# Finer-grained hand-offs at the two ends of the kernel: the first weight tile and its products, and the final residual, its squares and the output transposes

A Trainium2 kernel in raw Bass, reviewed for correctness before it was run.

## The reference

~~~python
import math
import jax, jax.numpy as jnp
from jax import lax
import numpy as np
D_MODEL = 1024
BATCH = 1
SEQ = 512
DEPTH = 2
N_MEM = 256
EPS = 1e-6
MLA_HEADS = 8
MLA_Q_RANK = 384
MLA_KV_RANK = 256
MLA_NOPE = 64
MLA_ROPE = 32
MLA_V = 64
ROPE_BASE = 10000.0
Q_BLOCK = 128
HG_HEADS = 4
HG_KEY = 128
HG_VAL = 128
HG_CHUNK = 64
HG_KW = HG_HEADS * HG_KEY
HG_VW = HG_HEADS * HG_VAL
GM_GROUPS = 4
GM_GROUP_CH = 128
GM_CHUNK = 128
GM_WIDTH = GM_GROUPS * GM_GROUP_CH
X_HEADS = 4
X_HEAD_DIM = D_MODEL // X_HEADS
D_FF = -(-8 * D_MODEL // (3 * 256)) * 256
IN_SIZES = (MLA_Q_RANK, MLA_KV_RANK, MLA_ROPE,
            HG_KW, HG_KW, HG_VW, HG_VW,
            2 * GM_WIDTH,
            3 * D_MODEL)
IN_WIDTH = sum(IN_SIZES)
kernel_name = "hybrid_mla_hgrn2_gmlp_block"
def rms_norm(x, g):
    xf = x.astype(jnp.float32)
    y = xf * lax.rsqrt(jnp.mean(xf * xf, axis=-1, keepdims=True) + EPS)
    return (y * g.astype(jnp.float32)).astype(x.dtype)
def layer_norm(x, g, b):
    xf = x.astype(jnp.float32)
    mu = jnp.mean(xf, axis=-1, keepdims=True)
    var = jnp.mean(jnp.square(xf - mu), axis=-1, keepdims=True)
    y = (xf - mu) * lax.rsqrt(var + EPS)
    return (y * g.astype(jnp.float32) + b.astype(jnp.float32)).astype(x.dtype)
def split_sizes(z, sizes):
    out, start = [], 0
    for s in sizes:
        out.append(z[..., start:start + s])
        start += s
    return out
def apply_rope(x, cos, sin):
    xf = x.astype(jnp.float32)
    x1, x2 = jnp.split(xf, 2, axis=-1)
    y = jnp.concatenate([x1 * cos - x2 * sin, x1 * sin + x2 * cos], axis=-1)
    return y.astype(x.dtype)
def mla(c_q, c_kv, k_r, q_norm, w_uq, kv_norm, w_ukv, cos, sin):
    B, S, _ = c_q.shape
    q = (rms_norm(c_q, q_norm) @ w_uq).reshape(B, S, MLA_HEADS, MLA_NOPE + MLA_ROPE)
    q_nope, q_rope = q[..., :MLA_NOPE], q[..., MLA_NOPE:]
    q_rope = apply_rope(q_rope, cos[:, :, None, :], sin[:, :, None, :])
    kv = (rms_norm(c_kv, kv_norm) @ w_ukv).reshape(B, S, MLA_HEADS, MLA_NOPE + MLA_V)
    k_nope, v = kv[..., :MLA_NOPE], kv[..., MLA_NOPE:]
    k_rope = apply_rope(k_r, cos, sin)
    q = jnp.concatenate([q_nope, q_rope], axis=-1)
    k = jnp.concatenate([k_nope, jnp.broadcast_to(k_rope[:, :, None, :], (B, S, MLA_HEADS, MLA_ROPE))], axis=-1)
    scale = (MLA_NOPE + MLA_ROPE) ** -0.5
    nb = S // Q_BLOCK
    q_blocks = q.reshape(B, nb, Q_BLOCK, MLA_HEADS, MLA_NOPE + MLA_ROPE).transpose(1, 0, 2, 3, 4)
    key_idx = jnp.arange(S)
    def block(args):
        qb, bi = args
        s = jnp.einsum('bqhd,bkhd->bhqk', qb, k).astype(jnp.float32) * scale
        q_idx = bi * Q_BLOCK + jnp.arange(Q_BLOCK)
        mask = key_idx[None, :] <= q_idx[:, None]
        s = jnp.where(mask[None, None], s, jnp.finfo(jnp.float32).min)
        p = jax.nn.softmax(s, axis=-1).astype(v.dtype)
        return jnp.einsum('bhqk,bkhd->bqhd', p, v)
    o = lax.map(block, (q_blocks, jnp.arange(nb)))
    return o.transpose(1, 0, 2, 3, 4).reshape(B, S, MLA_HEADS * MLA_V)
def hgrn2(q_in, f_in, i_in, g_in, lb, head_norm):
    B, S, _ = q_in.shape
    dt = q_in.dtype
    f32 = jnp.float32
    lb = lb.reshape(HG_HEADS, HG_KEY).astype(f32)
    fr = f_in.reshape(B, S, HG_HEADS, HG_KEY).astype(f32)
    log_f = jnp.logaddexp(jnp.log(lb), jnp.log1p(-lb) + jax.nn.log_sigmoid(fr))
    k = (1.0 - lb) * jax.nn.sigmoid(-fr)
    q = jax.nn.silu(q_in.astype(f32)).reshape(B, S, HG_HEADS, HG_KEY)
    v = i_in.astype(f32).reshape(B, S, HG_HEADS, HG_VAL)
    nc = S // HG_CHUNK
    def to_chunks(t, d):
        return t.reshape(B, nc, HG_CHUNK, HG_HEADS, d).transpose(1, 0, 3, 2, 4)
    causal = jnp.tril(jnp.ones((HG_CHUNK, HG_CHUNK), dtype=bool))
    def step(state, xs):
        qc, kc, vc, lfc = xs
        b = jnp.cumsum(lfc, axis=2)
        o_inter = jnp.einsum('bhck,bhkv->bhcv', qc * jnp.exp(b), state)
        diff = b[:, :, :, None, :] - b[:, :, None, :, :]
        decay = jnp.exp(jnp.where(causal[None, None, :, :, None], diff, -jnp.inf))
        attn = jnp.einsum('bhtk,bhtsk,bhsk->bhts', qc, decay, kc)
        o = o_inter + jnp.einsum('bhts,bhsv->bhtv', attn, vc)
        b_last = b[:, :, -1:, :]
        new_state = jnp.exp(b_last[:, :, 0, :])[..., None] * state + \
            jnp.einsum('bhsk,bhsv->bhkv', kc * jnp.exp(b_last - b), vc)
        return new_state, o
    state0 = jnp.zeros((B, HG_HEADS, HG_KEY, HG_VAL), f32)
    _, o = lax.scan(step, state0, (to_chunks(q, HG_KEY), to_chunks(k, HG_KEY),
                                   to_chunks(v, HG_VAL), to_chunks(log_f, HG_KEY)))
    o = o.transpose(1, 0, 3, 2, 4).reshape(B, S, HG_HEADS, HG_VAL)
    g = g_in.astype(f32).reshape(B, S, HG_HEADS, HG_VAL)
    o = rms_norm(o, head_norm) * jax.nn.silu(g)
    return o.reshape(B, S, HG_VW).astype(dt)
def gmlp(uv_in, ln_g, ln_b, w_s, b_s):
    B, S, _ = uv_in.shape
    u, v = jnp.split(jax.nn.gelu(uv_in, approximate=False), 2, axis=-1)
    v = layer_norm(v, ln_g, ln_b)
    nc = S // GM_CHUNK
    v = v.reshape(B, nc, GM_CHUNK, GM_GROUPS, GM_GROUP_CH)
    w = w_s * jnp.tril(jnp.ones((GM_CHUNK, GM_CHUNK), w_s.dtype))[None]
    mixed = jnp.einsum('gts,bnsgc->bntgc', w, v) + b_s.T[None, None, :, :, None]
    return u * mixed.reshape(B, S, GM_WIDTH)
def cross_attn(h, m, w_q, w_kv, w_o):
    B, S, _ = h.shape
    q = (h @ w_q).reshape(B, S, X_HEADS, X_HEAD_DIM)
    kv = (m @ w_kv).reshape(B, m.shape[1], 2, X_HEADS, X_HEAD_DIM)
    k, v = kv[:, :, 0], kv[:, :, 1]
    s = jnp.einsum('bqhd,bkhd->bhqk', q, k).astype(jnp.float32) * (X_HEAD_DIM ** -0.5)
    p = jax.nn.softmax(s, axis=-1).astype(v.dtype)
    o = jnp.einsum('bhqk,bkhd->bqhd', p, v).reshape(B, S, D_MODEL)
    return o @ w_o
def setup_inputs(seed: int = 0) -> dict:
    key = jax.random.key(seed)
    ks = iter(jax.random.split(key, 40))
    f32 = jnp.float32
    def w(shape, fan_in):
        return jax.random.normal(next(ks), shape, f32) * fan_in ** -0.5
    def gain(shape):
        return 1.0 + 0.05 * jax.random.normal(next(ks), shape, f32)
    L = DEPTH
    x = jax.random.normal(next(ks), (BATCH, SEQ, D_MODEL), f32)
    mem = jax.random.normal(next(ks), (BATCH, N_MEM, D_MODEL), f32)
    offset = jax.random.randint(next(ks), (BATCH, 1), 0, 1024, dtype=jnp.int32)
    positions = offset + jnp.arange(SEQ, dtype=jnp.int32)[None, :]
    return {
        "x": x, "mem": mem, "positions": positions,
        "mix_norm": gain((L, D_MODEL)),
        "w_in": w((L, D_MODEL, IN_WIDTH), D_MODEL),
        "mla_q_norm": gain((L, MLA_Q_RANK)),
        "mla_w_uq": w((L, MLA_Q_RANK, MLA_HEADS * (MLA_NOPE + MLA_ROPE)), MLA_Q_RANK),
        "mla_kv_norm": gain((L, MLA_KV_RANK)),
        "mla_w_ukv": w((L, MLA_KV_RANK, MLA_HEADS * (MLA_NOPE + MLA_V)), MLA_KV_RANK),
        "hg_lower_bounds": 0.5 * jax.random.normal(next(ks), (L, HG_KW), f32),
        "hg_head_norm": gain((L, HG_VAL)),
        "gm_ln_g": gain((L, GM_WIDTH)),
        "gm_ln_b": 0.02 * jax.random.normal(next(ks), (L, GM_WIDTH), f32),
        "gm_w_s": w((L, GM_GROUPS, GM_CHUNK, GM_CHUNK), GM_CHUNK),
        "gm_b_s": 1.0 + 0.02 * jax.random.normal(next(ks), (L, GM_GROUPS, GM_CHUNK), f32),
        "w_branch_a": w((L, MLA_HEADS * MLA_V, D_MODEL), MLA_HEADS * MLA_V),
        "w_branch_b": w((L, HG_VW, D_MODEL), HG_VW),
        "w_branch_c": w((L, GM_WIDTH, D_MODEL), GM_WIDTH),
        "w_mix_out": w((L, D_MODEL, D_MODEL), D_MODEL),
        "xa_norm": gain((L, D_MODEL)),
        "mem_norm": gain((L, D_MODEL)),
        "xa_w_q": w((L, D_MODEL, D_MODEL), D_MODEL),
        "xa_w_kv": w((L, D_MODEL, 2 * D_MODEL), D_MODEL),
        "xa_w_o": w((L, D_MODEL, D_MODEL), D_MODEL),
        "ffn_norm": gain((L, D_MODEL)),
        "ffn_w_in": w((L, D_MODEL, 2 * D_FF), D_MODEL),
        "ffn_w_out": w((L, D_FF, D_MODEL), D_FF),
        "final_norm": gain((D_MODEL,)),
    }
def reference(x, mem, positions, mix_norm, w_in, mla_q_norm, mla_w_uq, mla_kv_norm, mla_w_ukv,
              hg_lower_bounds, hg_head_norm, gm_ln_g, gm_ln_b, gm_w_s, gm_b_s,
              w_branch_a, w_branch_b, w_branch_c, w_mix_out,
              xa_norm, mem_norm, xa_w_q, xa_w_kv, xa_w_o,
              ffn_norm, ffn_w_in, ffn_w_out, final_norm):
    inv_freq = ROPE_BASE ** (-jnp.arange(0, MLA_ROPE, 2, dtype=jnp.float32) / MLA_ROPE)
    ang = positions.astype(jnp.float32)[..., None] * inv_freq
    cos, sin = jnp.cos(ang), jnp.sin(ang)
    gamma = jax.nn.softmax(hg_lower_bounds.astype(jnp.float32), axis=0)
    cums = jnp.cumsum(gamma, axis=0)
    lower_bounds = cums - cums[0:1]
    for l in range(DEPTH):
        h = rms_norm(x, mix_norm[l])
        z = h @ w_in[l]
        c_q, c_kv, k_r, hq, hf, hi, hg, guv, gates = split_sizes(z, IN_SIZES)
        y_a = mla(c_q, c_kv, k_r, mla_q_norm[l], mla_w_uq[l], mla_kv_norm[l], mla_w_ukv[l], cos, sin) @ w_branch_a[l]
        y_b = hgrn2(hq, hf, hi, hg, lower_bounds[l], hg_head_norm[l]) @ w_branch_b[l]
        y_c = gmlp(guv, gm_ln_g[l], gm_ln_b[l], gm_w_s[l], gm_b_s[l]) @ w_branch_c[l]
        g_a, g_b, g_c = jnp.split(jax.nn.sigmoid(gates), 3, axis=-1)
        x = x + (g_a * y_a + g_b * y_b + g_c * y_c) @ w_mix_out[l]
        h = rms_norm(x, xa_norm[l])
        m = rms_norm(mem, mem_norm[l])
        x = x + cross_attn(h, m, xa_w_q[l], xa_w_kv[l], xa_w_o[l])
        h = rms_norm(x, ffn_norm[l])
        gt, up = jnp.split(h @ ffn_w_in[l], 2, axis=-1)
        x = x + (jax.nn.silu(gt) * up) @ ffn_w_out[l]
    return rms_norm(x, final_norm)
_drawn_inputs = setup_inputs
def setup_inputs(seed=0):
    import zlib
    import numpy as np
    out = dict(_drawn_inputs(seed))
    spreads = {}
    factors = {'mla_q_norm': 8.0,
     'mla_kv_norm': 6.441,
     'hg_lower_bounds': 12.187,
     'gm_ln_g': 3.35,
     'gm_ln_b': 8.0,
     'gm_b_s': 6.175,
     'xa_norm': 8.0,
     'mem_norm': 5.479}
    for name, (base, spread) in spreads.items():
        noise = np.random.default_rng([zlib.crc32(name.encode()), seed]).standard_normal(out[name].shape)
        drawn = base * np.exp(spread * noise) if base else spread * noise
        out[name] = __import__('jax').numpy.asarray(drawn.astype(out[name].dtype))
    for name, factor in factors.items():
        out[name] = (out[name] * factor).astype(out[name].dtype)
    return out
~~~

## The kernel before

This version passed the check below.

Parts that the change does not touch are left out, as marked.

~~~python
from contextlib import ExitStack
import numpy as np
import concourse.bass as bass
from concourse import mybir
F32 = mybir.dt.float32
F32R = mybir.dt.float32r
BF16 = mybir.dt.bfloat16
I32 = mybir.dt.int32
ALU = mybir.AluOpType
ACT = mybir.ActivationFunctionType
AX = mybir.AxisListType
P = 128
DM, T, L, NM = 1024, 512, 2, 256
EPS = 1e-6
KT = DM // P
TT = T // P
QR, KVR, NOPE, ROPE, VD, HA = 384, 256, 64, 32, 64, 8
HG, CH = 4, 32
NCH = T // CH
XH, XD = 4, 256
FF = 2816
FT = FF // P
O_CQ, O_CKV = 0, QR
O_KR = O_CKV + KVR
O_HQ = O_KR + ROPE
O_HF, O_HI, O_HG = O_HQ + 512, O_HQ + 1024, O_HQ + 1536
O_GU = O_HQ + 2048
O_GV = O_GU + 512
O_GATE = O_GV + 512
NEG = -1e30
VECS = [("mix_norm", 8, L), ("final_norm", 8, 1), ("xa_norm", 8, L), ("mem_norm", 8, L), ("ffn_norm", 8, L), ("mla_q_norm", 3, L),
        ("mla_kv_norm", 2, L), ("hg_head_norm", 1, L), ("gm_ln_g", 4, L), ("gm_ln_b", 4, L),
        ("hg_lower_bounds", 4, L)]
VROW, VCUR, VN = {}, {}, {}
# ... lines 35 to 39 left out
VROWS, VCOLS = _r, _c
LEVELS = [16, 8, 4, 2, 1]
NL = len(LEVELS)
CUM, SUF = NL, NL + 1
C_ID, C_TRI, C_IDB, C_NEGB, C_SEG = 0, P, 2 * P, 5 * P // 2, 3 * P
C_MASK = C_SEG
C_FREQ = C_MASK + (NL + 1) * CH
CCOLS = C_FREQ + 2
TABLES = 4
# ... lines 49 to 65 left out
PART_OF = [(3,), (0, 1), (2,)]
PARTS = 3 * HA // 4
# ... lines 68 to 104 left out
PLAN = plan()
READERS_PLAN = list(PLAN)
# ... lines 107 to 109 left out
UNITS = [s[1:] for s in PLAN if s[0] == "u"]
UNIT_AT = {s: n for n, s in enumerate(UNITS)}
NU = len(UNITS)
FO_KT = [8, 8, 6]
GATES = [u for u in UNITS if u[0][:5] == "gate_"]
GATE_AT = {u: i for i, u in enumerate(GATES)}
Y_OF = [("y_" + u[0][-1], u[1]) for u in GATES]
NS, NR = 4, 3
LEFT_OUT = UNIT_AT[("y_b", 3)]
PLACE = [n + (n >= LEFT_OUT) for n in range(NU)]
# ... lines 120 to 122 left out
TOKEN_MAJOR = ("gv", "hi")
PRODUCTS = {"qn": 2, "qr": 2, "kn": 4, "v": TT}
TRANSFERS = {"qn": QR // P, "qr": QR // P, "kn": KVR // P, "v": KVR // P}
# ... lines 126 to 143 left out
def build(nc, a, out, known):
# ... lines 145 to 148 left out
    with ExitStack() as ctx:
        sems = {}
        def sem(name):
            if name not in sems:
                sems[name] = ctx.enter_context(nc.semaphore(name))
# ... lines 154 to 184 left out
        TILE = 2048
# ... lines 186 to 215 left out
        RA, RB, RC = B0 + 8, B0 + 16, B0 + 24
# ... lines 217 to 225 left out
        W = RC + 8
# ... lines 227 to 299 left out
        PS = ctx.enter_context(nc.psum_tensor("PS", [P, 8, 512], F32))
        X_BANK = [0, 1, 6, 0, 1, 7, 6, 0]
# ... lines 302 to 317 left out
        X_BY = ["scalar", "vector"] * (KT // 2)
# ... lines 319 to 360 left out
        def transfers(n):
            return TRANSFERS.get(UNITS[n][0], 1)
        def weights_of(n, t, slots, b=0):
            kt, m = shape_of(*UNITS[n])
            t = t[:, PLACE[n] % slots, :]
# ... lines 366 to 374 left out
        def _(sp):
# ... lines 376 to 379 left out
            for l in each_layer("sync"):
                for n, (name, j) in enumerate(UNITS):
                    kt, m = shape_of(name, j)
                    sp.wait_ge(*low_done(l, user(PLACE[n] - NR)))
                    if (name, j) == ("cq", 0) or name in ("qn", "qr", "kn", "v"):
                        sp.sem_inc(sem("cq_slot_free"), 1)
# ... lines 386 to 423 left out
            sp.dma_start(*stored(TT - 1, 512, DM)).then_inc(sem("out_stored"), 16)
        def raw_in(l, n):
            s = PLACE[n] % NR
            same = [q for q in range(NU) if PLACE[q] % NR == s]
            return sem(f"raw_in{s}"), l * 16 * sum(map(transfers, same)) + 16 * sum(transfers(q) for q in same if q <= n)
        @block.gpsimd
        def _(pool):
            starts("gpsimd")
            nc.gpsimd.memset(ones[:], 1.0).then_inc(*did("gpsimd", "ones_set"))
            ends("gpsimd")
        @block.tensor
        def _(pe):
# ... lines 436 to 461 left out
            def sum_of_squares(l, o, *step):
                pe.wait_ge(*after(l, "sum_lo", *step))
                nc.tensor.matmul(o, onesR[:], sumH[:], start=True, stop=False)
                nc.tensor.matmul(o, onesR[:], sumL[:], start=False, stop=True).then_inc(*did("tensor", *step))
            pe.wait_ge(*after(None, "ones_set"))
            busy(9)
            pe.wait_ge(sem("ident_in"), 16)
            def x_transposed(kt, b):
                if kt % 2 == 0:
                    pe.wait_ge(sem(f"x_in{kt // 2}"), 16)
                for i in range(TT):
                    last = nc.tensor.transpose(PS[:, b, i * P:(i + 1) * P], xin[:, i, kt * P:(kt + 1) * P], ident[:])
                last.then_inc(sem("x_turned"), 1)
            x_transposed(0, X_BANK[0])
            pe.wait_ge(sem("vectors_in"), 16)
            nc.tensor.transpose(PS[:, 6, 0:VROWS], rows[0:VROWS, :], ident[0:VROWS, 0:VROWS]).then_inc(sem("vectors_turned"), 1)
            x_transposed(1, X_BANK[1])
            busy(8)
            BEGUN = {"xo": KT // 2, "y_a": 2}
            def unit(l, name, j, begin=False):
                n = UNIT_AT[(name, j)]
                s = PLACE[n] % NS
                kts, m = shape_of(name, j)
                first = l == 0 and (name, j) == UNITS[0]
                if first:
                    pe.wait_ge(*high_done(l, n))
                else:
                    pe.wait_ge(*low_done(l, n))
                def product(o, xh, xl, first=True, last=True, key=None, k0=0, ks=None):
                    for k in ks or range(kts):
                        if key:
                            pe.wait_ge(*after(l, *key(k)))
                        w0, w1 = wH[:, s, k * m:(k + 1) * m], wL[:, s, k * m:(k + 1) * m]
                        nc.tensor.matmul(o, w0, xh(k0 + k), start=(first and k == 0), stop=False)
                        nc.tensor.matmul(o, w0, xl(k0 + k), start=False, stop=False)
                        ins = nc.tensor.matmul(o, w1, xh(k0 + k), start=False, stop=(last and k == kts - 1))
                    return ins
                def in_two(xh, xl, key):
                    if begin:
                        return product(take(l, me, ("ev", name, j)), xh, xl, key=key, ks=range(BEGUN[name]))
                    return product(PS[:, counted["bank"][(l, me)], :], xh, xl, key=key, ks=range(BEGUN[name], kts))
                me = ("u", name, j)
                tile = lambda t: (lambda k: t[:, k, :])
                from_h = ("gu", "hq", "hf", "hg", "cq", "ckv", "gate_a", "gate_b", "gate_c", "xq", "fg", "fu")
                if name in from_h:
                    key = None
                    if name == "xq" and j == 0:
                        key = lambda k: ("h_lo", "xa", k)
                    if name == "fg" and j == 0:
                        key = lambda k: ("h_lo", "ffn", k)
                    o = take(l, me, ("sc", name, j))[0:m, :]
                    ins = product(o, tile(hH), tile(hL), key=key)
                elif name == "kr":
                    o = take(l, me, ("sc", name, j))
                    for k in range(kts):
                        both = wH[:, s, k * m:(k + 1) * m]
                        nc.tensor.matmul(o, both, hH[:, k, :], start=(k == 0), stop=False)
                        ins = nc.tensor.matmul(o, both, hL[:, k, :], start=False, stop=(k == kts - 1))
                elif name in TOKEN_MAJOR:
                    if j == 0:
                        tm_banks[:] = [take(l, (name, i), (name + "_ev", i)) for i in range(TT)]
                    if first:
                        for k in range(kts):
                            pe.wait_ge(sem("mix_h_ready"), k + 1)
                            for i in range(TT):
                                for x_ in (hH, hL):
                                    nc.tensor.matmul(tm_banks[i], x_[:, k, i * P:(i + 1) * P], wH[:, s, k * m:(k + 1) * m],
                                                     start=(k == 0 and x_ is hH), stop=False)
                        for kt in (2, 3):
                            x_transposed(kt, X_BANK[kt])
                        pe.wait_ge(*low_done(l, n))
                        for i in range(TT):
                            for k in range(kts):
                                ins = nc.tensor.matmul(tm_banks[i], hH[:, k, i * P:(i + 1) * P], wL[:, s, k * m:(k + 1) * m], start=False, stop=False)
                        ins.then_inc(*did("tensor", *me))
                        for kt in range(4, KT):
                            if kt >= 6:
                                pe.wait_ge(*x_copied(kt - 4))
                            x_transposed(kt, X_BANK[kt])
                        return
                    if name == "gv":
                        pe.wait_ge(sem("mix_h_ready"), l * KT + kts * (j + 1))
                    passes = [((hH, wH), (hL, wH), (hH, wL))]
                    for q, some in enumerate(passes):
# ... lines 546 to 618 left out
            for l in each_layer("tensor"):
                for step in PLAN:
# ... lines 621 to 625 left out
                    elif step == ("norm", "mix"):
                        o = take(l, ("nrm", "mix"), ("std", "mix"))
                        pe.wait_ge(*after(l, "sqs", "mix"))
                        for i in range(TT):
                            ins = nc.tensor.matmul(o[:, i:i + 1], sqs[:, i * P:(i + 1) * P], ones[:, 0:1], start=True, stop=True)
                        ins.then_inc(*did("tensor", "nrm", "mix"))
                    elif kind == "spread":
                        o = take(l, ("spread",), ("rh", "mix"))
# ... lines 634 to 647 left out
                    elif kind == "gm_sum":
                        o = take(l, ("gm_sum",), ("gb", 3))
                        pe.wait_ge(*after(l, "gwT", 3))
                        nc.tensor.matmul(o, ones[:], gwT[:].rearrange("p g t -> p (g t)"), start=True, stop=True).then_inc(*did("tensor", "gm_sum"))
                    elif kind == "gm_mix":
                        for g in range(4):
# ... lines 654 to 666 left out
                    elif kind == "hg_attn":
# ... lines 668 to 671 left out
                        for i in range(2):
                            for n in range(NL + 1):
                                for c in range(4):
# ... lines 675 to 678 left out
                                    ins = nc.tensor.matmul(o[c * CH:(c + 1) * CH, col0:col0 + CH], k_, q_, start=True, stop=True)
                        ins.then_inc(*did("tensor", "hg_attn", h, half))
                    elif kind == "hg_state":
                        h = step[1]
# ... lines 683 to 832 left out
                            o = take(l, ("x_v", h, d), ("xo_lo", 2 * h + d))
                            for kb in range(2):
                                if kb == 0:
                                    pe.wait_ge(*last_of_these(l, [("ev", "xv", h // 2, 1), ("xpt", h, 0)]))
                                else:
                                    pe.wait_ge(*after(l, "xpt", h, kb))
                                c0 = h * XD + d * P
                                v_hi, v_lo = (t[:, kb, c0:c0 + P] for t in (xvH, xvL))
                                p_hi, p_lo = xptH[:, h % 2, kb, :], xqL[:, 2 * h + kb, :]
                                nc.tensor.matmul(o, v_hi, p_hi, start=(kb == 0), stop=False)
                                nc.tensor.matmul(o, v_hi, p_lo, start=False, stop=False)
                                ins = nc.tensor.matmul(o, v_lo, p_hi, start=False, stop=(kb == 1))
                            ins.then_inc(*did("tensor", "x_v", h, d))
            ends("tensor")
            norm_bank = take(None, ("nrm", "final"), ("std", "final"), keep=True)
            pe.wait_ge(*after(None, "sqs", "mix", KT - 2))
            for q in range(TT):
                nc.tensor.matmul(norm_bank[:, q:q + 1], sqs[:, q * P:(q + 1) * P], ones[:, 0:1], start=(q == 0), stop=False, skip_group_check=True)
            for i, g in [(0, 0), (1, 0), (2, 0), (3, 0), (0, 1), (1, 1), (2, 1), (3, 1)]:
                if (i, g) == (0, 1):
                    pe.wait_ge(*after(None, "sq", "final"))
                    for q in range(TT):
                        ins = nc.tensor.matmul(norm_bank[:, q:q + 1], sq[:, (KT - 1) % 2, q * P:(q + 1) * P], ones[:, 0:1], start=False, stop=True, skip_group_check=True)
                    ins.then_inc(*did("tensor", "nrm", "final"))
                o = take(None, ("out_t", i, g), ("otok", i, g))
                pe.wait_ge(*after(None, "final_g", 4 * g + 3))
                for k in range(4):
                    ins = nc.tensor.transpose(o[:, k * P:(k + 1) * P], xT[:, 4 * g + k, i * P:(i + 1) * P], ident[:])
                ins.then_inc(*did("tensor", "out_t", i, g))
        @block.scalar
        def _(act):
            starts("scalar")
            act.dma_start(ident[:], a["consts"][:, C_ID:C_ID + P]).then_inc(sem("ident_in"), 16)
            def high(l, which, j, gain_):
                nc.scalar.activation(hH[:, j, :], xT[:, j, :], ACT.Copy, scale=gain_).then_inc(*did("scalar", "h_hi", which, j))
            def square_of(l, which, j):
                nc.scalar.activation(sqs[:] if j == 0 else sq[:, j % 2, :], xT[:, j, :], ACT.Square)\
                    .then_inc(*did("scalar", "sq", which, j))
            def x_in(kt):
                act.wait_ge(sem("x_turned"), kt + 1)
                nc.scalar.activation(xT[:, kt, :], PS[:, X_BANK[kt], :], ACT.Copy).then_inc(sem("x_by_scalar"), 1)
            def high_in(kt):
                act.wait_ge(*x_copied(kt))
                if kt == 0:
                    act.wait_ge(*after(None, "vecs"))
                high(None, "start", kt, vecs[:, VROW["mix_norm"] + kt:VROW["mix_norm"] + kt + 1])
            def split(l, n):
                act.wait_ge(*raw_in(l, n))
                if PLACE[n] >= NS:
                    nm, j = UNITS[user(PLACE[n] - NS)]
                    act.wait_ge(*after(l, *last_of(nm, j)))
                elif l:
                    act.wait_ge(*after(l - 1, "u", *UNITS[user(PLACE[n] - NS + NU + 1)]))
                if UNITS[n][0] in ("qn", "kn"):
                    nc.scalar.activation(weights_of(n, wH, NS, 1), weights_of(n, raw, NR, 1), ACT.Copy)
                nc.scalar.activation(weights_of(n, wH, NS), weights_of(n, raw, NR), ACT.Copy).then_inc(sem("weights_high"), 1)
            def residual(l, j, which, last_unit):
                act.wait_ge(*after(l, "ev", last_unit, j))
                if which != "mix" or j < 2:
                    high(l, which, j, col({"mix": "mix_norm", "xa": "xa_norm", "ffn": "ffn_norm"}[which], j))
                if j >= 3:
                    act.wait_ge(*after(l, "sqs", which, j - 2))
                square_of(l, which, j)
            def sum_high(l, total, *step):
                act.wait_ge(*after(l, *total))
                nc.scalar.activation(sumH[:], sqs[:], ACT.Copy).then_inc(*did("scalar", "sum_hi", *step))
            def root(l, which):
                sum_high(l, ("sqs", which), "nrm", which)
                act.wait_ge(*after(l, "nrm", which))
                nc.scalar.activation(rh[:], bank("nrm", which), ACT.Sqrt, scale=1.0 / DM, bias=EPS).then_inc(*did("scalar", "std", which))
            nc.scalar.preload_act_table_set("silu_and_others")
            x_in(0)
            high_in(0)
            split(0, 0)
            high_in(1)
            for l in each_layer("scalar"):
                if l == 0:
                    act.wait_ge(*after(None, "cur", "start"))
                    split(0, 1)
                    for kt in range(2, KT, 2):
                        x_in(kt)
                        act.wait_ge(*x_copied(kt))
                        high(l, "mix_last", kt, col("mix_norm", kt))
                        act.wait_ge(*x_copied(kt + 1))
                        high(l, "mix_last", kt + 1, col("mix_norm", kt + 1))
                        if kt < 6:
                            split(0, kt // 2 + 1)
                else:
                    act.wait_ge(*after(l - 1, "ev", "fo", 3))
                    for k in (2, 3):
                        high(l, "mix_last", k, col("mix_norm", k))
                    act.wait_ge(*earlier(l, "vector"))
# ... lines 925 to 932 left out
                for step in READERS_PLAN:
                    kind = step[0]
                    if kind == "u":
# ... lines 936 to 944 left out
                        elif name in TOKEN_MAJOR:
                            if j == 3:
                                for i in range(TT):
# ... lines 948 to 953 left out
                                    else:
                                        nc.scalar.activation(hvt[i][:], bank("hi", i), ACT.Copy, scale=rmt[:, i:i + 1]).then_inc(*did("scalar", "hi_ev", i))
                        elif name in ("hq", "hg"):
                            act.wait_ge(*after(l, "sc", name, j))
# ... lines 958 to 963 left out
                        elif name in ("cq", "ckv"):
# ... lines 965 to 968 left out
                            else:
                                s_ = ytmp[:] if j == 0 else csq[:]
                                if j == 0:
                                    act.wait_ge(*after(l, "norm_q_sum"))
                                    act.wait_ge(*after(l, "ev", "y_c", 7))
                            nc.scalar.activation(s_, src, ACT.Square).then_inc(*did("scalar", "ev", name, j))
                            if (name, j) == ("cq", 2):
                                sum_high(l, ("norm_q_sum",), "norm_q")
                            if name == "ckv":
                                nc.scalar.activation(ckH[:, j, :], src, ACT.Copy, scale=col("mla_kv_norm", j)).then_inc(*did("scalar", "ckv_hi", j))
                        elif name == "kr":
                            act.wait_ge(*after(l, "sc", name, j))
                            for to, of in ((0, P // 2), (P // 2, 0)):
                                act.dma_start(krs[to:to + P // 2, :], krt[of:of + P // 2, :]).then_inc(sem("kr_swapped"), 16)
                        elif name == "v":
                            for i in range(TT):
                                act.wait_ge(*after(l, "u", name, i))
                                if i == 0:
                                    act.wait_ge(*after(l, "rkt_r"))
                                nc.scalar.activation(mv[:, i, :], bank("u", name, i), ACT.Copy, scale=rkt[:, i:i + 1]).then_inc(*did("scalar", "ev", name, i))
                        elif name == "xk":
                            act.wait_ge(*after(l, *me))
                            nc.scalar.activation(xkH[:, j, :], bank(*me)[:, 0:NM], ACT.Copy).then_inc(*did("scalar", "xk_hi", j))
                        elif name == "xv":
                            if j % 4 == 3:
# ... lines 994 to 1001 left out
                        elif name == "xq":
                            act.wait_ge(*after(l, "sc", "xq", j))
                            nc.scalar.activation(xqH[:, j, :], xq[:, j % 2, :], ACT.Copy).then_inc(*did("scalar", "xq_hi", j))
                        elif name == "fg":
                            act.wait_ge(*after(l, "sc", name, j))
# ... lines 1007 to 1013 left out
                    elif step == ("norm", "mix"):
                        act.wait_ge(*after(l, "nrm", "mix"))
                        nc.scalar.activation(rmt[:], bank("nrm", "mix")[:, 0:TT], ACT.Sqrt, scale=1.0 / DM, bias=EPS).then_inc(*did("scalar", "std", "mix"))
                    elif kind == "spread":
                        act.wait_ge(*after(l, "spread"))
                        nc.scalar.activation(rh[:], bank("spread"), ACT.Copy).then_inc(*did("scalar", "rh", "mix"))
                    elif kind == "norm":
                        root(l, step[1])
# ... lines 1022 to 1027 left out
                    elif kind == "sin" and l == 0:
# ... lines 1029 to 1031 left out
                        act.wait_ge(*own(l, "scalar"))
                        nc.scalar.activation(cosT[:], cosT[:], ACT.Square).then_inc(*did("scalar", "cos"))
                    elif kind == "f_0":
                        j = step[1]
# ... lines 1036 to 1060 left out
                    elif kind == "gm_mix":
                        for g in range(4):
                            act.wait_ge(*after(l, "gc", g))
                            nc.scalar.activation(gcH[:, g, :], gu[:, g, :], ACT.Copy).then_inc(*did("scalar", "gc_hi", g))
                    elif kind == "hg_b":
                        h = step[1]
# ... lines 1067 to 1071 left out
                    elif kind == "hg_suft":
                        h = step[1]
                        act.wait_ge(*after(l, "hg_suft", h))
                        if h:
                            act.wait_ge(*after(l, "hg_state", h - 1))
                        nc.scalar.activation(suft[:].rearrange("p i c -> p (i c)"), bank("hg_suft", h), ACT.Copy).then_inc(*did("scalar", "suft", h))
                    elif kind == "hg_out":
                        h = step[1]
# ... lines 1080 to 1089 left out
                    elif kind == "hg_ob":
                        h = step[1]
                        act.wait_ge(*after(l, "o_t", h))
                        nc.scalar.activation(obH[:, h, :], onrm[:], ACT.Copy).then_inc(*did("scalar", "ob_hi", h))
                    elif kind == "cq_split":
                        act.wait_ge(*after(l, "hg_out", HG - 1))
                        for k in range(QR // P):
                            nc.scalar.activation(cqH[:, k, :], cq[k][:], ACT.Copy, scale=col("mla_q_norm", k)).then_inc(*did("scalar", "cq_hi", k))
                    elif kind == "norm_q":
                        act.wait_ge(*after(l, kind))
# ... lines 1100 to 1104 left out
                    elif kind == "rkv":
                        act.wait_ge(*after(l, "rkv_b"))
                        act.wait_ge(*after(l, "norm_q_sum"))
                        nc.scalar.activation(rkv[:], bank("rkv"), ACT.Copy).then_inc(*did("scalar", "rkv"))
                    elif kind == "mla_s":
                        s = step[1]
# ... lines 1111 to 1121 left out
                    elif kind == "mla_t":
# ... lines 1123 to 1127 left out
                        for q in (0, 1):
                            nc.scalar.activation(mpt[:, q, 0:n], bank("mla_t", s, q)[:, 0:n], ACT.Copy).then_inc(*did("scalar", "pt", s, q))
                    elif kind == "mla_v":
                        s = step[1]
                        act.wait_ge(*after(l, "mla_v", s))
                        dst, src = heads_of(oaH, s), bank("mla_v", s)
                        nc.scalar.activation(dst, src[:, 0:2 * dst.shape[-1]].rearrange("p (c t) -> p c t", c=2), ACT.Copy).then_inc(*did("scalar", "oa_hi", s))
                        if s == PARTS - 1:
                            act.dma_start(mt[:], a["mem"][0].rearrange("(i p) d -> p i d", p=P)).then_inc(sem("mem_in"), 16)
# ... lines 1137 to 1157 left out
                    elif kind == "x_t":
# ... lines 1159 to 1161 left out
                        for kb in range(2):
                            act.wait_ge(*after(l, "x_t", h, kb))
                            nc.scalar.activation(xptH[:, h % 2, kb, :], bank("x_t", h, kb), ACT.Copy).then_inc(*did("scalar", "xpt_hi", h, kb))
                    elif kind == "x_v":
                        h = step[1]
                        for d in range(2):
                            act.wait_ge(*after(l, "x_v", h, d))
                            nc.scalar.activation(xoH[:, 2 * h + d, :], bank("x_v", h, d), ACT.Copy).then_inc(*did("scalar", "xo_hi", 2 * h + d))
                    if kind == "u" and step[1] == "y_a":
                        j = step[2]
                        act.wait_ge(*after(l, "acc", "y_a", j))
                        nc.scalar.activation(mgH[:, j, :], acc[:, j, :], ACT.Copy, scale=0.5).then_inc(*did("scalar", "mg_hi", j))
                    if kind == "u" and step[1] == "fu":
                        j = step[2]
                        act.wait_ge(*after(l, "ev", "fu", j))
                        nc.scalar.activation(fH[:, j, :], fm[:, j % 2, :], ACT.Copy).then_inc(*did("scalar", "f_hi", j))
            ends("scalar")
            nc.scalar.preload_act_table_set("sqrt_and_others")
            for kt in range(KT):
                act.wait_ge(*after(None, "ev", "fo", kt) if kt >= 2 else (sem("mix_h_ready"), L * KT + kt + 1))
                if kt == KT - 1:
                    nc.scalar.activation(sq[:, kt % 2, :], xT[:, kt, :], ACT.Square).then_inc(*did("scalar", "sq", "final"))
                nc.scalar.activation(xT[:, kt, :], xT[:, kt, :], ACT.Copy, scale=vecs[:, VROW["final_norm"] + kt:VROW["final_norm"] + kt + 1])\
                    .then_inc(*did("scalar", "final_g", kt))
            act.wait_ge(*after(None, "nrm", "final"))
            nc.scalar.activation(rft, bank("nrm", "final")[:, 0:TT], ACT.Sqrt, scale=1.0 / DM, bias=EPS)\
                .then_inc(*did("scalar", "std", "final"))
            act.wait_ge(*after(None, "rstd", "final"))
            for i in range(TT):
                act.wait_ge(*after(None, "out_t", i, 0))
                nc.scalar.activation(otok[:, i, 0:512], bank("out_t", i, 0), ACT.Copy, scale=rft[:, i:i + 1]).then_inc(*did("scalar", "otok", i, 0))
            act.wait_ge(*own(None, "scalar"))
            act.dma_start(*stored(TT - 1, 0, 512)).then_inc(sem("out_stored"), 16)
            act.wait_ge(sem("out_stored"), 16 * (TT + 1))
        @block.vector
        def _(dve):
            starts("vector")
            V = nc.vector
            dve.wait_ge(*after(None, "ones_set"))
            V.tensor_copy(onesR[:], ones[:]).then_inc(*did("vector", "onesR"))
            dve.wait_ge(sem("vectors_turned"), 1)
            V.tensor_copy(vecs[:, 0:VROWS], PS[:, 6, 0:VROWS]).then_inc(*did("vector", "vecs"))
# ... lines 1204 to 1206 left out
            def low_x(l, which, j, hi, gain_):
                dve.wait_ge(*after(l, "h_hi", hi, j))
                V.scalar_tensor_tensor(out=hL[:, j, :], in0=xT[:, j, :], scalar=gain_, in1=hH[:, j, :].bitcast(F32),
                                       op0=ALU.mult, op1=ALU.subtract)\
                    .then_inc(*((sem("mix_h_ready"), 1) if which == "mix" else did("vector", "h_lo", which, j)))
            def add_square(l, which, j, sq_of, last=False):
                if j < 1:
                    return
                dve.wait_ge(*after(l, "sq", sq_of, j))
                dve.wait_ge(*own(l, "vector"))
                V.tensor_tensor(sqs[:], sqs[:], sq[:, j % 2, :], ALU.add).then_inc(
                    *(did("vector", "sqs", which) if last else did("vector", "sqs", which, j)))
            def x_in(kt):
                dve.wait_ge(sem("x_turned"), kt + 1)
                V.tensor_copy(xT[:, kt, :], PS[:, X_BANK[kt], :]).then_inc(sem("x_by_vector"), 1)
            def low_in(kt):
                low_x(None, "mix", kt, "start", vecs[:, VROW["mix_norm"] + kt:VROW["mix_norm"] + kt + 1])
            x_in(1)
            low_in(0)
            low_in(1)
            def residual(l, name, j, which, step):
                dve.wait_ge(*after(l, *step))
                V.tensor_tensor(xT[:, j, :], xT[:, j, :], bank(*step) if name != "fo" else bank("fo", j), ALU.add)\
                    .then_inc(*did("vector", "ev", name, j))
                g = {"mix": "mix_norm", "xa": "xa_norm", "ffn": "ffn_norm"}[which]
                for k in ([j - 1] if j and name != "fo" else []) + ([KT - 1] if j == KT - 1 and which != "mix" else []):
                    low_x(l, which, k, which, col(g, k))
                    add_square(l, which, k, which, last=(k == KT - 1))
            def normed(l, me, dst, src, scale):
                V.tensor_tensor(dst, src, scale, ALU.mult).then_inc(*did("vector", *me))
            def low(l, dst, src, hi, waits, *step):
                dve.wait_ge(*after(l, *waits))
                V.tensor_tensor(dst, src, hi.bitcast(F32), ALU.subtract).then_inc(*did("vector", *step))
            def sum_low(l, *step):
                low(l, sumL[:], sqs[:], sumH[:], ("sum_hi",) + step, "sum_lo", *step)
            def angle_op(k):
                x_ = ang[:]
                if k < 2:
                    return V.tensor_copy(x_, pos[:]) if k == 0 else V.tensor_scalar(x_, x_, freq[:, 0:1], None, ALU.mult)
                k -= 2
                red_, turns = red[:], kk[:]
# ... lines 1248 to 1261 left out
            def weight_low(l, n):
                dve.wait_ge(*high_done(l, n))
                if UNITS[n][0] in ("qn", "kn"):
                    V.tensor_tensor(weights_of(n, wL, NS, 1), weights_of(n, raw, NR, 1), weights_of(n, wH, NS, 1).bitcast(F32), ALU.subtract)
# ... lines 1266 to 1268 left out
            for l in each_layer("vector"):
# ... lines 1270 to 1283 left out
                for step in READERS_PLAN:
# ... lines 1285 to 1293 left out
                    elif kind == "lb" and l == 0:
                        R = VROW["hg_lower_bounds"]
# ... lines 1296 to 1309 left out
                        elif step[1] == 1:
                            dve.wait_ge(*after(l, "lb_exp"))
                            V.tensor_tensor(top, lay(e, 0), lay(e, 1), ALU.add).then_inc(*did("vector", "lb_sum"))
                            for k in range(2, L):
                                dve.wait_ge(*own(l, "vector"))
                                V.tensor_tensor(top, top, lay(e, k), ALU.add).then_inc(*did("vector", "lb_sum", k))
                            dve.wait_ge(*own(l, "vector"))
                            V.reciprocal(top, top).then_inc(*did("vector", "lb_r"))
                            dve.wait_ge(*own(l, "vector"))
                            V.tensor_tensor(by_layer(e), by_layer(e), every(top), ALU.mult).then_inc(*did("vector", "lb_g"))
                            for k in range(1, L):
                                dve.wait_ge(*own(l, "vector"))
                                V.tensor_tensor(lay(e, k), lay(e, k), lay(e, k - 1), ALU.add).then_inc(*did("vector", "lb_c", k))
                            dve.wait_ge(*own(l, "vector"))
                            V.tensor_tensor(by_layer(lbw[:, 7]), by_layer(e), every(lay(e, 0)), ALU.subtract).then_inc(*did("vector", "lb_l"))
                            dve.wait_ge(*own(l, "vector"))
                            V.tensor_scalar(lbw[:, 6], lbw[:, 7], -1.0, 1.0, ALU.mult, ALU.add).then_inc(*did("vector", "lb_one"))
                            dve.wait_ge(*own(l, "vector"))
                            V.tensor_scalar(small, src, 2.0 ** -62, None, ALU.max).then_inc(*did("vector", "lb_a"))
# ... lines 1329 to 1331 left out
                        else:
# ... lines 1333 to 1340 left out
                            dve.wait_ge(*own(l, "vector"))
                            V.tensor_tensor(lbv[:, 1:3, :], large, rest, ALU.add).then_inc(*did("vector", "lb_log"))
                            dve.wait_ge(*own(l, "vector"))
                            V.tensor_scalar(lbv[:, 3, :], lbv[:, 2, :], -1.0, None, ALU.mult).then_inc(*did("vector", "lb_neg"))
# ... lines 1345 to 1351 left out
                    elif kind == "sin" and l == 0:
                        dve.wait_ge(*after(l, "cos"))
                        V.tensor_scalar(cosT[:], cosT[:], -2.0, 1.0, ALU.mult, ALU.add).then_inc(*did("vector", "cosines"))
                    elif kind == "gm_ws":
                        dve.wait_ge(sem("tables_in"), 16 * TABLES)
# ... lines 1357 to 1367 left out
                    elif kind == "gm_var":
# ... lines 1369 to 1371 left out
                        for i in range(TT):
                            V.tensor_scalar(gv[:, i, :], gv[:, i, :], gms[:, 1, i:i + 1], gms[:, 3, i:i + 1], ALU.add, ALU.mult).then_inc(*did("vector", "gm_n", i))
                    elif kind == "gm_sum":
                        V.memset(restart[:], 1.0).then_inc(*did("vector", "restart_1"))
# ... lines 1376 to 1379 left out
                        for g in range(4):
                            V.scalar_tensor_tensor(out=gbs[:, g, :], in0=bank("gm_sum")[:, g * P:(g + 1) * P], scalar=col("gm_ln_b", g),
                                                   in1=gbs[:, g, :], op0=ALU.mult, op1=ALU.add).then_inc(*did("vector", "gb", g))
                    elif kind == "gm_mix":
                        for g in range(4):
                            dve.wait_ge(*after(l, "gm_mix", g))
                            dve.wait_ge(*own(l, "vector"))
                            V.scalar_tensor_tensor(out=ytmp[:].rearrange("p (i t) -> p i t", i=TT),
                                                   in0=bank("gm_mix", g).rearrange("p (i t) -> p i t", i=TT), scalar=col("gm_ln_g", g),
                                                   in1=gbs[:, g:g + 1, :].broadcast_to([P, TT, P]), op0=ALU.mult, op1=ALU.add).then_inc(*did("vector", "gm_b", g))
                            dve.wait_ge(*own(l, "vector"))
                            V.tensor_tensor(gu[:, g, :], gu[:, g, :], ytmp[:], ALU.mult).then_inc(*did("vector", "gc", g))
# ... lines 1392 to 1704 left out
def kernel(**inputs):
# ... lines 1706 to 1711 left out
    for _ in range(3):
        nc = bacc.Bacc("TRN2", target_bir_lowering=False, num_devices=1, dynamic_dma_scratch_size=1024)
        a = {name: nc.dram_tensor("in_" + name, v.shape, mybir.dt.from_np(v.dtype), kind="ExternalInput").ap()
             for name, v in arrays.items()}
        out = nc.dram_tensor("out", (1, T, DM), F32, kind="ExternalOutput").ap()
# ... lines 1717 to 1720 left out
~~~

## The change

The change shortens the serial chains at the start and end of the kernel. At the start, the scalar engine rounds the first weight tile in two halves. The tensor engine begins the high-part products as soon as the first half and the first high activation tile are ready, and waits for the low activation tile only when its own products come up. At the end, the last residual addition, its square and the row-sum matmuls run in two token halves that overlap across engines, and the norm sum is finished before the output transposes, which now go token block by token block.

~~~diff
--- before.py
+++ after.py
@@ -483,9 +483,9 @@
                 s = PLACE[n] % NS
                 kts, m = shape_of(name, j)
                 first = l == 0 and (name, j) == UNITS[0]
                 if first:
-                    pe.wait_ge(*high_done(l, n))
+                    pe.wait_ge(*after(None, "first_high"))
                 else:
                     pe.wait_ge(*low_done(l, n))
                 def product(o, xh, xl, first=True, last=True, key=None, k0=0, ks=None):
                     for k in ks or range(kts):
@@ -521,11 +521,15 @@
                     if j == 0:
                         tm_banks[:] = [take(l, (name, i), (name + "_ev", i)) for i in range(TT)]
                     if first:
                         for k in range(kts):
-                            pe.wait_ge(sem("mix_h_ready"), k + 1)
-                            for i in range(TT):
-                                for x_ in (hH, hL):
+                            if k:
+                                pe.wait_ge(*high_done(l, n))
+                            pe.wait_ge(*after(None, "h_hi", "start", k))
+                            for x_ in (hH, hL):
+                                if x_ is hL:
+                                    pe.wait_ge(sem("mix_h_ready"), k + 1)
+                                for i in range(TT):
                                     nc.tensor.matmul(tm_banks[i], x_[:, k, i * P:(i + 1) * P], wH[:, s, k * m:(k + 1) * m],
                                                      start=(k == 0 and x_ is hH), stop=False)
                         for kt in (2, 3):
                             x_transposed(kt, X_BANK[kt])
@@ -847,14 +851,14 @@
             norm_bank = take(None, ("nrm", "final"), ("std", "final"), keep=True)
             pe.wait_ge(*after(None, "sqs", "mix", KT - 2))
             for q in range(TT):
                 nc.tensor.matmul(norm_bank[:, q:q + 1], sqs[:, q * P:(q + 1) * P], ones[:, 0:1], start=(q == 0), stop=False, skip_group_check=True)
-            for i, g in [(0, 0), (1, 0), (2, 0), (3, 0), (0, 1), (1, 1), (2, 1), (3, 1)]:
-                if (i, g) == (0, 1):
-                    pe.wait_ge(*after(None, "sq", "final"))
-                    for q in range(TT):
-                        ins = nc.tensor.matmul(norm_bank[:, q:q + 1], sq[:, (KT - 1) % 2, q * P:(q + 1) * P], ones[:, 0:1], start=False, stop=True, skip_group_check=True)
-                    ins.then_inc(*did("tensor", "nrm", "final"))
+            for q in range(TT):
+                if q % 2 == 0:
+                    pe.wait_ge(*after(None, "sq", "final", q // 2))
+                ins = nc.tensor.matmul(norm_bank[:, q:q + 1], sq[:, (KT - 1) % 2, q * P:(q + 1) * P], ones[:, 0:1], start=False, stop=True, skip_group_check=True)
+            ins.then_inc(*did("tensor", "nrm", "final"))
+            for i, g in [(0, 0), (0, 1), (1, 0), (1, 1), (2, 0), (2, 1), (3, 0), (3, 1)]:
                 o = take(None, ("out_t", i, g), ("otok", i, g))
                 pe.wait_ge(*after(None, "final_g", 4 * g + 3))
                 for k in range(4):
                     ins = nc.tensor.transpose(o[:, k * P:(k + 1) * P], xT[:, 4 * g + k, i * P:(i + 1) * P], ident[:])
@@ -902,9 +906,12 @@
                 nc.scalar.activation(rh[:], bank("nrm", which), ACT.Sqrt, scale=1.0 / DM, bias=EPS).then_inc(*did("scalar", "std", which))
             nc.scalar.preload_act_table_set("silu_and_others")
             x_in(0)
             high_in(0)
-            split(0, 0)
+            act.wait_ge(*raw_in(0, 0))
+            for c in (slice(0, HG * P), slice(HG * P, 2 * HG * P)):
+                nc.scalar.activation(weights_of(0, wH, NS)[:, c], weights_of(0, raw, NR)[:, c], ACT.Copy)\
+                    .then_inc(*(did("scalar", "first_high") if c.start == 0 else (sem("weights_high"), 1)))
             high_in(1)
             for l in each_layer("scalar"):
                 if l == 0:
                     act.wait_ge(*after(None, "cur", "start"))
@@ -1177,11 +1184,14 @@
                         nc.scalar.activation(fH[:, j, :], fm[:, j % 2, :], ACT.Copy).then_inc(*did("scalar", "f_hi", j))
             ends("scalar")
             nc.scalar.preload_act_table_set("sqrt_and_others")
             for kt in range(KT):
-                act.wait_ge(*after(None, "ev", "fo", kt) if kt >= 2 else (sem("mix_h_ready"), L * KT + kt + 1))
                 if kt == KT - 1:
-                    nc.scalar.activation(sq[:, kt % 2, :], xT[:, kt, :], ACT.Square).then_inc(*did("scalar", "sq", "final"))
+                    for half, c in enumerate((slice(0, T // 2), slice(T // 2, T))):
+                        act.wait_ge(*(after(None, "ev", "fo", kt) if half else after(None, "last_half")))
+                        nc.scalar.activation(sq[:, kt % 2, c], xT[:, kt, c], ACT.Square).then_inc(*did("scalar", "sq", "final", half))
+                else:
+                    act.wait_ge(*after(None, "ev", "fo", kt) if kt >= 2 else (sem("mix_h_ready"), L * KT + kt + 1))
                 nc.scalar.activation(xT[:, kt, :], xT[:, kt, :], ACT.Copy, scale=vecs[:, VROW["final_norm"] + kt:VROW["final_norm"] + kt + 1])\
                     .then_inc(*did("scalar", "final_g", kt))
             act.wait_ge(*after(None, "nrm", "final"))
             nc.scalar.activation(rft, bank("nrm", "final")[:, 0:TT], ACT.Sqrt, scale=1.0 / DM, bias=EPS)\
@@ -1225,9 +1235,13 @@
             low_in(0)
             low_in(1)
             def residual(l, name, j, which, step):
                 dve.wait_ge(*after(l, *step))
-                V.tensor_tensor(xT[:, j, :], xT[:, j, :], bank(*step) if name != "fo" else bank("fo", j), ALU.add)\
+                c = slice(0, T)
+                if (l, name, j) == (L - 1, "fo", KT - 1):
+                    V.tensor_tensor(xT[:, j, 0:T // 2], xT[:, j, 0:T // 2], bank("fo", j)[:, 0:T // 2], ALU.add).then_inc(*did("vector", "last_half"))
+                    c = slice(T // 2, T)
+                V.tensor_tensor(xT[:, j, c], xT[:, j, c], (bank(*step) if name != "fo" else bank("fo", j))[:, c], ALU.add)\
                     .then_inc(*did("vector", "ev", name, j))
                 g = {"mix": "mix_norm", "xa": "xa_norm", "ffn": "ffn_norm"}[which]
                 for k in ([j - 1] if j and name != "fo" else []) + ([KT - 1] if j == KT - 1 and which != "mix" else []):
                     low_x(l, which, k, which, col(g, k))
~~~

## The check

The check is the build for the chip, then a run in the instruction-level simulator with its race detector on. The run must end, and the outputs must be finite and agree with the reference within bounds. The ways it can end:

A. it passes
B. a data race: two accesses to the same memory (SBUF, PSUM or DRAM) that nothing orders, a PSUM bank conflict among them
C. a semaphore race: a wait that different increments can meet, or an increment or clear that is not ordered with a wait and can change what the wait sees
D. deadlock or hang: instructions wait on each other for ever, whether the build finds the cycle, the simulator stops, or the run times out
E. NaN or inf turns up in an output or on the way
F. wrong values: finite, but they differ from the reference by more than the check allows
G. a read of memory that was never written or still holds another tile's data, or an access out of bounds
H. the build refuses the kernel: no space, an operand or instruction that the hardware rules do not allow, or a check of the builder such as low-precision accumulation
I. the chip stops the program with an error

## The review, before the run

**First weight tile (`wH`, slot 0).** The products read `wH[:, s, k * m:(k + 1) * m]`. The `gv` wait `l * KT + kts * (j + 1)` over four j and KT = 8 gives kts = 2, and a full token-major bank gives m = 512. The new slices 0:512 and 512:1024 are therefore exactly the k = 0 and k = 1 blocks.
- k = 0 is guarded by `after(None, "first_high")`, and k = 1 by `high_done(l, n)`.
- `weights_high` still gets one increment for unit 0, now from the second half, so all later counts stand.
- The vector engine's `weight_low` itself waits for `weights_high` alone before it reads both halves. For the first half, that wait relies on in-order completion on the scalar engine. `split` already relies on it for `qn` and `kn`, where the first activation carries no increment.
- The inlined code drops only branches of `split` that unit 0 at l = 0 never took.

**Activation tiles.** `hH[:, k, :]` is written by `high(None, "start", kt, ...)` for kt 0 and 1. The tensor engine now waits on `after(None, "h_hi", "start", k)`, the same key the vector engine uses in `low_x`. `hL` is still behind `mix_h_ready` ≥ k + 1. Using `after(None, ...)` inside the layer loop has precedent in `after(None, "cur", "start")`.

**Ordering that the old, later wait supplied.** The first matmuls may now start before the vector engine has read bank 1 in `x_in(1)`. This is harmless only if no `tm_banks` entry is bank 1. `X_BANK` uses 0, 1, 6 and 7, and those banks receive transposes while the `gv` sums stay open, so the four `gv` banks must be the other four. The transposes into banks 6 and 0 still follow the `mix_h_ready` ≥ 2 wait at k = 1.

**Accumulation.** Moving `x_` outside `i` leaves one group per bank. Each bank gets `start` once, on `hH` at k = 0.

**Deadlock at the start.** The scalar order is `high_in(0)`, both weight halves, `high_in(1)`. The last waits for vector `x_in(1)`, which needs a transpose issued before any unit. There is no cycle.

**Last residual.** The two additions cover columns 0:256 and 256:512 of `xT[:, 7, :]`. They are adjacent in the vector stream, so `last_half` carries all the earlier vector ordering that `ev fo 7` did. That includes the read of `sq[:, 1, :]` by the square sum for tile 5, which protects the rewrite of that slot. The bank is released on `ev fo 7`, after the second half. The extra count in one layer is safe if counts are kept per layer; steps such as `lb_sum`, which exist only at l = 0, show that layers already differ.

**Final squares.** Half 0 waits for `last_half` and half 1 for `ev fo 7`. The in-place `final_g` copy follows both waits, so it cannot touch an unfinished half. The tensor engine waits for half `q // 2` at q = 0 and 2, and columns q * 128 fall in the matching half. Concurrent accesses touch disjoint bytes.

**Norm bank.** q = 0 starts the bank, the other columns find clear bits and overwrite, and the second round adds. This follows the Trainium skill's PSUM page, where `first_mm` clears bits over the whole bank. `nrm final` is signalled on the last matmul.

**Output transposes.** One bank is kept, leaving seven for eight transposes. In rotation the eighth, (3,1), reuses the bank of (0,0). That bank is freed by `otok 0 0`, which needs only `nrm`, `std`, `rstd` and `out_t 0 0`, all issued earlier. Scalar consumes g = 0 by ascending i, matching the new order; the vector's g = 1 reads are presumably the same.

**Numerics.** The sums are the same up to accumulation order.

**Least trust.** `weights_of(0, wH, NS)[:, c]` assumes a flat two-dimensional view, and the return line is not shown. The flat reads of `wH` by the tensor engine make that likely. A hidden reader of the old key `("sq", "final")` is the other unknown; the only visible one was rewritten.

Chances: A 88%, B 4%, C 1%, D 2%, E 0.5%, F 1.5%, G 1%, H 1.5%, I 0.5%.

Forecast: A

## The result

The version failed with a data race.

~~~text
RaceCondition: Single-core race (core 0)
WRITE(xT_49) without proper synchronization with prior op READ(xT_49) which is Activation instruction #1180, but this WRITE is only synchronized with Activation instructions through #1172.
Prior Instruction I-15963 : ACT Activation wait:S[vector_done]>=1411 out=[dt.float32@sq_76_set+512:[[1024, 128], [1, 256]]] in=[dt.float32@xT_49_set+3584:[[4096, 128], [1, 256]], 0, 1, 0] func=ActivationFunctionType.Square  update:S[scalar_done]++1
Current Instruction I-15966 : ACT Activation out=[dt.float32@xT_49_set+3584:[[4096, 128], [1, 512]]] in=[dt.float32@xT_49_set+3584:[[4096, 128], [1, 512]], 0, dt.float32@vecs_64_set+23:[[128, 128], [1, 1]], 0] func=ActivationFunctionType.Copy  update:S[scalar_done]++1
~~~

## The repair

A later version passed the same check. Against the failing version:

~~~diff
--- before.py
+++ after.py
@@ -1183,18 +1183,19 @@
                         act.wait_ge(*after(l, "ev", "fu", j))
                         nc.scalar.activation(fH[:, j, :], fm[:, j % 2, :], ACT.Copy).then_inc(*did("scalar", "f_hi", j))
             ends("scalar")
             nc.scalar.preload_act_table_set("sqrt_and_others")
             for kt in range(KT):
                 if kt == KT - 1:
                     for half, c in enumerate((slice(0, T // 2), slice(T // 2, T))):
                         act.wait_ge(*(after(None, "ev", "fo", kt) if half else after(None, "last_half")))
                         nc.scalar.activation(sq[:, kt % 2, c], xT[:, kt, c], ACT.Square).then_inc(*did("scalar", "sq", "final", half))
+                    act.wait_ge(*own(None, "scalar"))
                 else:
                     act.wait_ge(*after(None, "ev", "fo", kt) if kt >= 2 else (sem("mix_h_ready"), L * KT + kt + 1))
                 nc.scalar.activation(xT[:, kt, :], xT[:, kt, :], ACT.Copy, scale=vecs[:, VROW["final_norm"] + kt:VROW["final_norm"] + kt + 1])\
                     .then_inc(*did("scalar", "final_g", kt))
             act.wait_ge(*after(None, "nrm", "final"))
             nc.scalar.activation(rft, bank("nrm", "final")[:, 0:TT], ACT.Sqrt, scale=1.0 / DM, bias=EPS)\
                 .then_inc(*did("scalar", "std", "final"))
             act.wait_ge(*after(None, "rstd", "final"))
             for i in range(TT):
~~~

## Why

The fault is in the tail of the scalar engine's program, at the last trip of `for kt in range(KT)`, kt = 7. The change replaced one `Square` of the whole row by two half-row squares. It then fell through to the unchanged in-place copy `nc.scalar.activation(xT[:, kt, :], xT[:, kt, :], ACT.Copy, ...)`. That copy writes all 512 columns that the two squares read, and no wait stands between the second square and the copy.

The offsets in the message identify the pair. `xT_49_set+3584` is 7 × 512, so the row is `xT[:, 7, :]`. `sq_76_set+512` with `[1, 256]` is `sq[:, 1, 0:256]`, because (KT - 1) % 2 = 1. The prior instruction is therefore the half-0 square, and its `S[vector_done]>=1411` is the `last_half` wait. The current instruction is the `final_g` copy, with `[1, 512]` in and out and no wait printed on it.

The waits before the copy are on the vector engine: `last_half`, then `ev fo 7`. They order the residual additions before the squares and the copy. They cannot tell the scalar engine that its own square has finished, because the vector engine waits for neither square before it signals `ev fo 7`. Whatever they carry back about scalar progress is older.

The numbers fit this. Seven `final_g` copies, kt 0 to 6, stand in front of the half-0 square. If #1173 to #1179 are those copies, #1180 is that square and #1172 is the last activation before them. This is a count that fits, not something the message states.

The version before had the same kind of pair: one `Square` over `xT[:, kt, :]` followed directly by the in-place copy, also with no own-engine wait, and it passed. At least two things differ now. The flagged square is no longer the instruction directly before the copy, and its range is half the copy's range where it used to be identical. The `ev fo 7` wait also stands between the two now. The evidence does not settle which difference took away the tolerance. It also does not settle whether the half-1 square, directly in front of the copy, would have been reported too, since the message names one pair.

The repair adds one line after the two squares: `act.wait_ge(*own(None, "scalar"))`. The body of `own` is left out. The kernel uses it the same way before the in-place `Square` of `cosT` and before the store of `otok`, as a wait for the engine's own earlier instructions. Both squares increment the scalar counter through `did("scalar", "sq", "final", half)`, and the message shows `S[scalar_done]++1`. The wait thus puts both reads before the write. That is a real ordering, not a way round the check.

The repair's diff has no other changed line. The split first weight tile, the reordered `gv` products, the split residual, the two-part norm sum and the new transpose order all stand in the version that passed. None of them had to change for the pass.

## On a chip

Harm on a chip looks unlikely, though no page measures this write-after-read on ScalarE and nothing was run on one. The Trainium skill's "ScalarE: Activation LUTs" gives about 186 + 0.833 × 256 ≈ 399 ns for the half-1 square and about 93 ns of overlap between neighbouring activations, so the half-0 read should be over well before the copy starts. The copy would also reach column 256 only some 213 ns after its start, behind the half-1 read; this is an inference from those rates.

## The review in hindsight

The review missed the fault in the paragraph "Final squares". The step that went wrong is "The in-place `final_g` copy follows both waits, so it cannot touch an unfinished half."

That sentence checks only the vector engine's writes against the copy. It assumes without checking that the scalar engine's own squares have finished reading `xT[:, 7, :]` when the copy writes it. Each wait stands before its own square, and the vector steps behind both waits depend on neither square, so neither wait can cover them. The review treated program order on one engine as enough.

The code gave a hint before any run. The in-place `cosT` square has `act.wait_ge(*own(l, "scalar"))` directly in front of it, and the vector code repeats `dve.wait_ge(*own(l, "vector"))` between dependent steps, in `gm_mix` also before `ytmp` is overwritten after the previous trip's read. The change put two half-range reads before a full-range write with no such line. The old single square also lacked the wait, so its passing proved only that exact form, an adjacent read of an identical range.

The review's other findings, on the weight halves, `hL`, the norm bank and the transpose order, are consistent with the later version, which keeps all of that code and passed.

## What to carry to other kernels

When one instruction is split into pieces, check again every later instruction on the same engine that overwrites what it read, in-place updates above all. A wait on another engine whose signal does not itself depend on the read says nothing about when the read ends. A pair that passed without an own-engine wait may have passed only because of its exact form, here an in-place copy over the same range that the square had read; after the split, put a wait on the engine's own counter, or an explicit drain, between the reads and the overwrite.
